# A change to a kernel

A Trainium2 kernel in Tile. Each change is traced through the code before it is run; then its result is given, and at the end why.

## The inputs

From the reference program:

~~~python
D_MODEL = 1024
BATCH = 1
SEQ = 1024
DEPTH = 2
DEC_BATCH = 1
DEC_SEQ = 512
PAST_LEN = 128
GRID_W = 64
BLOCK = 128
EPS = 1e-6
ROPE_THETA = 10000.0
A_HEADS = 8
A_KV_HEADS = 2
A_HEAD_DIM = 64
A_GROUP = A_HEADS // A_KV_HEADS
A_WIDTH = A_HEADS * A_HEAD_DIM
A_KV_WIDTH = A_KV_HEADS * A_HEAD_DIM
B_HEADS = 4
B_KEY_DIM = 64
B_VAL_DIM = 128
RET_CHUNK = 128
B_QK_WIDTH = B_HEADS * B_KEY_DIM
B_V_WIDTH = B_HEADS * B_VAL_DIM
C_HEADS = 16
C_KV_HEADS = 2
C_HEAD_DIM = 64
C_GROUP = C_HEADS // C_KV_HEADS
C_WIDTH = C_HEADS * C_HEAD_DIM
C_KV_WIDTH = C_KV_HEADS * C_HEAD_DIM
WINDOW = 128
REL_BUCKETS = 32
REL_MAX_DIST = 128
AB_SPLITS = [A_WIDTH, A_KV_WIDTH, A_KV_WIDTH, A_WIDTH, B_QK_WIDTH, B_QK_WIDTH, B_V_WIDTH, B_V_WIDTH]
AB_IN = sum(AB_SPLITS)
AB_OUT = A_WIDTH + B_V_WIDTH
C_IN = 2 * C_WIDTH + 2 * C_KV_WIDTH
C_OUT = C_WIDTH
N_EVEN = (DEPTH + 1) // 2
N_ODD = DEPTH // 2
kernel_name = 'hybrid_axial_retention_window_encoder'
F32 = jnp.float32
def setup_inputs(seed: int = 0) -> dict:
    key = jax.random.key(seed)
    ks = jax.random.split(key, 12)
    nrm = jax.random.normal
    base_decay = np.log(-np.log(1.0 - 2.0 ** (-5.0 - np.arange(B_HEADS)))).astype(np.float32)
    return {
        'x_prompt': nrm(ks[0], (BATCH, SEQ, D_MODEL), F32),
        'x_sample': nrm(ks[1], (DEC_BATCH, DEC_SEQ, D_MODEL), F32),
        'norm_g': 1.0 + 0.02 * nrm(ks[2], (DEPTH, D_MODEL), F32),
        'w_in_ab': nrm(ks[3], (N_EVEN, D_MODEL, AB_IN), F32) * (D_MODEL ** -0.5),
        'qk_norm_a': 1.0 + 0.02 * nrm(ks[4], (N_EVEN, 2, A_HEAD_DIM), F32),
        'ret_decay': jnp.asarray(base_decay) + 0.05 * nrm(ks[5], (N_EVEN, 2, B_HEADS), F32),
        'w_out_ab': nrm(ks[6], (N_EVEN, AB_OUT, D_MODEL), F32) * (AB_OUT ** -0.5),
        'w_in_c': nrm(ks[7], (N_ODD, D_MODEL, C_IN), F32) * (D_MODEL ** -0.5),
        'sink_c': 0.5 * nrm(ks[8], (N_ODD, C_HEADS), F32),
        'w_out_c': nrm(ks[9], (N_ODD, C_OUT, D_MODEL), F32) * (C_OUT ** -0.5),
        'rel_bias': 0.5 * nrm(ks[10], (REL_BUCKETS, C_HEADS), F32),
        'final_norm': 1.0 + 0.02 * nrm(ks[11], (D_MODEL,), F32),
    }
def setup_inputs(seed=0):
    import zlib
    import numpy as np
    out = dict(_drawn_inputs(seed))
    spreads = {}
    factors = {'norm_g': 3.317, 'qk_norm_a': 8.0, 'sink_c': 64.0, 'final_norm': 8.002}
    for name, (base, spread) in spreads.items():
        noise = np.random.default_rng([zlib.crc32(name.encode()), seed]).standard_normal(out[name].shape)
        drawn = base * np.exp(spread * noise) if base else spread * noise
        out[name] = __import__('jax').numpy.asarray(drawn.astype(out[name].dtype))
    for name, factor in factors.items():
        out[name] = (out[name] * factor).astype(out[name].dtype)
    return out
~~~

## The kernel

This version passes the check below. Parts that the changes do not touch are left out, as marked.

~~~python
import numpy as np
import concourse.bass as bass
import concourse.tile as tile
from concourse import mybir
from concourse.masks import make_identity
from concourse._compat import with_exitstack
F32 = mybir.dt.float32
F32R = mybir.dt.float32r
AF = mybir.ActivationFunctionType
ALU = mybir.AluOpType
AX = mybir.AxisListType
PSUM = bass.MemoryType.PSUM
DRAM = bass.MemoryType.DRAM
P = 128
D = 1024
KT = D // P
NB = 12
SEQS = ((0, 8), (8, 12))
NG = 3
GB = 4
CW = 256
ORDER = (2, 0, 1)
BLOCKS = tuple(t * GB + j for t in ORDER for j in range(GB))
PAIRS = tuple(b // 2 for b in BLOCKS[::2])
EPS = 1e-6
PRE_A = 23
POST_A = 2
LAG_B = 4
RATE_C, RATE_T = 3.40, 3.40
NEG = -1e30
@with_exitstack
def trunk_kernel(ctx, tc, x, xT, wab, woab, wc, woc, gT, qkg, ret, sink, relb, fng,
                 ropeA, ropeB, dist, kdist, qdist, onehot, wmask, out_p0, out_p1, out_s):
    nc = tc.nc
    dma = nc.sync.dma_start
    const = ctx.enter_context(tc.tile_pool(name="const", bufs=1))
    xp = ctx.enter_context(tc.tile_pool(name="xp", bufs=1))
    wp = ctx.enter_context(tc.tile_pool(name="wp", bufs=1))
    st = ctx.enter_context(tc.tile_pool(name="st", bufs=1))
    wk = ctx.enter_context(tc.tile_pool(name="wk", bufs=1))
    pp = ctx.enter_context(tc.tile_pool(name="pp", bufs=1, space=PSUM))
    dr = ctx.enter_context(tc.tile_pool(name="dr", bufs=1, space=DRAM))
    BUFS = dict(E=12, S4=3, S2=3, H=4, Q=8, T=2, O=2)
    SIZE = dict(E=512, S4=1024, S2=512, H=512, Q=512, T=512, O=512)
    def buf(tag, name, n=None, dt=F32):
        t = wk.tile([P, SIZE[tag]], dt, tag=tag, name=name, bufs=BUFS[tag])
        return t if n is None else t[:, :n]
    def ps_s(name):
        return pp.tile([P, 512], F32, tag="s", name=name, bufs=5)
    def ps_t(name):
        return pp.tile([P, 512], F32, tag="s", name=name, bufs=5)
    ring = dict(all=[0, 1, 2], fill=[0, 1, 2], out=[0, 1, 2], i=0)
    def ps_p(name, use="fill"):
        free = ring[use]
        ring["i"] = next(i % 3 for i in range(ring["i"] + 1, ring["i"] + 4) if i % 3 in free)
        return pp.tile([P, 512], F32, tag=f"pj{ring['i']}", name=name, bufs=1)
    def ps_any(name):
        return ps_p(name, "all")
    def small(name, n, bufs=2):
        return st.tile([P, n], F32, tag=name, name=name, bufs=bufs)
    order = mybir.DependencyInfo(mybir.DependencyClass.NoSync, mybir.DependencyReason.DATA)
    pace = dict(after=None, marks=[], lag=5)
    def mark(i):
        pace["marks"].append(i.ins.name)
    def paced(fn):
        m = pace["marks"]
        pace["after"] = m[-1 - pace["lag"]] if len(m) > pace["lag"] else None
        fn()
        pace["after"] = None
    def mm(ps, lhsT, rhs, start, stop):
        i = nc.tensor.matmul(ps, lhsT=lhsT, rhs=rhs, start=start, stop=stop)
        if pace["after"] is not None:
            tc.add_manual_dep(i.ins, pace["after"], order, reason="a filler keeps to its place in the pipeline")
            pace["after"] = None
        return i
    def bcast(ap, n):
        return bass.AP(ap.tensor, ap.offset, [[0, P], [1, n]])
    def rstd_of(ss, n, width, r=None):
        ms = small("ms", 8, 3)[:, :width]
        nc.vector.tensor_scalar(ms, ss, 1.0 / n, EPS, ALU.mult, ALU.add)
        if r is None:
            r = small("rstd", 8, 4)[:, :width]
        nc.gpsimd.tensor_tensor(r, ms, nhalf[:, :width], ALU.pow)
        return r
    def scale_pool(o, i, s):
        nc.gpsimd.tensor_scalar(o, i, s, 1.0, ALU.mult, ALU.mult)
    def split(hi, lo, src, scale, pool=False):
        if scale is None:
            nc.scalar.activation(hi, src, AF.Copy)
            nc.vector.tensor_tensor(lo, src, hi.bitcast(F32), ALU.subtract)
        else:
            if pool:
                scale_pool(hi, src, scale)
            else:
                nc.scalar.activation(hi, src, AF.Copy, scale=scale)
            nc.vector.scalar_tensor_tensor(lo, src, scale, hi.bitcast(F32), ALU.mult, ALU.subtract)
    X = {}
    def new_x(k, t):
        for s in "hl":
            X[s, k, t] = xp.tile([P, 512], F32R, tag=f"x{s}{k}{t}", name=f"x{s}{k}{t}")
    def split_x(src, k, t, scale, pool=False):
        new_x(k, t)
        split(X["h", k, t], X["l", k, t], src, scale, pool)
    def load_w(arr, c, tag, lo=None, hook=None, ks=range(KT), raws=None):
        ts = {}
        for i in (k // 2 for k in ks[::2]):
            if raws is None:
                raw = wp.tile([P, 2 * CW], F32, tag="wraw", name="wraw", bufs=2)
                dma(out=raw, in_=arr[c, :, 2 * i:2 * i + 2, :].rearrange("p k n -> p (k n)"))
            else:
                raw = raws[i]
            w = wp.tile([P, 2, 2 * CW], F32R, tag=tag, name=tag, bufs=4)
            nc.gpsimd.tensor_scalar(w[:, 0, :], raw, 1.0, 1.0, ALU.mult, ALU.mult)
            (lo or nc.gpsimd).tensor_tensor(w[:, 1, :], raw, w[:, 0, :].bitcast(F32), ALU.subtract)
            ts[i] = w
            if hook is not None:
                hook(i)
        def get(s, k, a=0, n=CW):
            o = (k % 2) * CW + a
            return ts[k // 2][:, s, o:o + n]
        return get
    def proj_tm_k(ps, w, b, k, ks=range(KT)):
        t, o = b // GB, (b % GB) * P
        xh, xl = X["h", k, t][:, o:o + P], X["l", k, t][:, o:o + P]
        mm(ps, xh, w(0, k), k == ks[0], False)
        mm(ps, xh, w(1, k), False, False)
        mm(ps, xl, w(0, k), False, k == ks[-1])
    def proj_tm(ps, w, b, ks=range(KT)):
        for k in ks:
            proj_tm_k(ps, w, b, k, ks)
    def proj_pair(w, b, name):
        ps = ps_any(name)
        for j in range(2):
            proj_tm(ps[:, j * CW:(j + 1) * CW], w, b + j)
        return ps
    def proj_fm_k(ps, w, a, t, k, ks=range(KT)):
        mm(ps, w(0, k, a, P), X["h", k, t], k == ks[0], False)
        mm(ps, w(0, k, a, P), X["l", k, t], False, False)
        mm(ps, w(1, k, a, P), X["h", k, t], False, k == ks[-1])
    def transpose(o, i):
        return nc.tensor.transpose(o, i, ident)
    def sumsq(src, acc):
        junk = buf("O", "junk", src.shape[-1])
        nc.scalar.activation(junk, src, AF.Square, accum_out=acc)
    def block_rstd(parts, r=None):
        ss = small("ss", 4, 4)[:, :len(parts)]
        for i, p in enumerate(parts):
            sumsq(p, ss[:, i:i + 1])
        tot = small("ssum", 1, 4)
        nc.vector.tensor_reduce(tot, ss, AX.X, ALU.add)
        return rstd_of(tot, D, 1, r)
    def to_x(blocks, t, layer):
        for k in range(KT):
            ps = ps_t("trx")
            for j in range(GB):
                transpose(ps[:, j * P:(j + 1) * P], blocks[j][k // 4][:, (k % 4) * P:(k % 4 + 1) * P])
            split_x(ps, k, t, g_sb[:, layer * KT + k:layer * KT + k + 1])
    def load_block(src, name, tag="E"):
        hs = []
        for i in range(2):
            h = buf(tag, f"{name}{i}")
            dma(out=h, in_=src[:, i * 512:(i + 1) * 512])
            hs.append(h)
        return hs
    stored, gated, owed = {}, set(), []
    def settle():
        while owed:
            owed.pop(0)()
    def gate_pieces(w, j, k, t, gd, od, scale):
        ps = ps_p("psg")
        for kk in range(KT):
            proj_fm_k(ps, w, j * P, t, kk)
            if kk == 3:
                settle()
            if kk < KT - 1:
                yield
        with tc.high_priority():
            if scale is None:
                th = z = buf("T", "th")
                src = ps
            else:
                src = z = buf("T", "gz")
                nc.vector.tensor_tensor(z, ps, scale(t), ALU.mult)
                th = buf("T", "th")
            nc.scalar.activation(th, src, AF.Tanh, scale=0.5)
            if scale is None:
                nc.vector.scalar_tensor_tensor(z, th, 1.0, src, ALU.add, ALU.mult)
            else:
                nc.gpsimd.tensor_scalar(th, th, 1.0, 1.0, ALU.add, ALU.mult)
                nc.gpsimd.tensor_tensor(z, th, z, ALU.mult)
        if stored.get((id(od), k, t)) == GB:
            o = buf("T" if scale is None else "Q", "go")
            dma(out=o, in_=od[k][t])
            gated.add((id(gd), k, t))
            def product():
                nc.gpsimd.tensor_tensor(z, z, o, ALU.mult)
                dma(out=gd[k][t], in_=z)
            owed.append(product)
        else:
            dma(out=gd[k][t], in_=z)
        yield
    def gate_stream(warr, c0, gd, od, chunks, scale=None):
        for c in chunks:
            w = load_w(warr, c0 + c, "wg")
            for t in ORDER:
                for j in range(2):
                    yield from gate_pieces(w, j, 2 * c + j, t, gd, od, scale)
        settle()
    class Fill:
        def __init__(self, gen, rate):
            self.gens, self.rate, self.acc = [gen], rate, 0.0
        def step(self):
            self.acc += self.rate
            while self.acc >= 1.0:
                self.acc -= 1.0
                paced(self.one)
        def one(self):
            while self.gens:
                try:
                    return next(self.gens[0])
                except StopIteration:
                    self.gens.pop(0)
        def rest(self):
            while self.gens:
                self.one()
    def stage(name):
        s = wp.tile([P, 2, 2 * CW], F32R, tag="wg", name=name, bufs=4)
        return s[:, 0, :].bitcast(F32), s[:, 1, :].bitcast(F32)
    def mix_fm(t, ks, od, gd):
        for k in ks:
            o, g = stage("mo")
            if (id(gd), k, t) in gated:
                dma(out=o, in_=gd[k][t])
            else:
                dma(out=o, in_=od[k][t])
                dma(out=g, in_=gd[k][t])
                nc.gpsimd.tensor_tensor(o, o, g, ALU.mult)
            split_x(o, k, t, 0.5)
            yield
    def out_proj_fm(t, warr, ks, res, dst, finish, prev, lo, keep=False):
        acc = buf("T", "acc")
        ys = []
        for c in range(4):
            w = load_w(warr, c, "w", lo, None, ks)
            for a in range(2):
                k = 2 * c + a
                y, sq = (buf("Q", "y"), stage("sq")[0]) if keep else stage("y")
                dma(out=y, in_=res(k))
                ys.append(y)
                ps = ps_p("pso")
                for kk in ks:
                    proj_fm_k(ps, w, a * P, t, kk, ks)
                    if kk != ks[-1]:
                        yield
                for side in ahead[:1] + (prev or []):
                    next(side, None)
                nc.vector.tensor_tensor(y, ps, y, ALU.add)
                if not keep:
                    dma(out=dst[k][t], in_=y)
                nc.scalar.activation(sq if k else acc, y, AF.Square)
                if k:
                    nc.gpsimd.tensor_tensor(acc, acc, sq, ALU.add)
                yield
        dg, one = stage("dg")
        nc.gpsimd.memset(one[:, :P], 1.0)
        ps = ps_s("ssq")
        for j in range(GB):
            mm(ps[:, j:j + 1], acc[:, j * P:(j + 1) * P], one[:, 0:1], True, True)
        r = rstd_of(ps[:, :GB], D, GB)
        ps = ps_s("R")
        for j in range(GB):
            nc.vector.tensor_scalar(dg[:, j * P:(j + 1) * P], ident, r[:, j:j + 1], None, ALU.mult)
            mm(ps[:, j * P:(j + 1) * P], one[:, :P], dg[:, j * P:(j + 1) * P], True, True)
        rb = buf("T", "rb")
        nc.scalar.activation(rb, ps, AF.Copy)
        yield
        def fin():
            for k in range(KT):
                y = ys[k]
                if not keep:
                    y = stage("yn")[0] if prev is None else buf("Q", "yn")
                    dma(out=y, in_=dst[k][t])
                finish(t, k, y, rb)
                yield
        if prev is None:
            late.append(fin())
        else:
            yield from fin()
    late, ahead = [], []
    def drain(gens):
        while gens:
            for _ in gens.pop():
                pass
    def out_proj(t, warr, ks, res, finish):
        def fetch(c):
            raws = {}
            for i in (k // 2 for k in ks[::2]):
                raws[i] = buf("E", "wraw")
                dma(out=raws[i], in_=warr[c, :, 2 * i:2 * i + 2, :].rearrange("p k n -> p (k n)"))
            return raws
        def convert(c, raws):
            return load_w(warr, c, "wg" if c % 2 else "w", nc.vector, None, ks, raws)
# ... lines 303 to 306 left out
        for c in range(4):
            w = ws[c]
            if c < 3:
                with tc.high_priority():
                    ws.append(convert(c + 1, raws))
                    raws = fetch(c + 2) if c < 2 else None
            for j in range(GB):
                ps = ps_any("pso")[:, :CW]
                proj_tm(ps, w, t * GB + j, ks)
                sl = x1[j][c // 2][:, (c % 2) * CW:(c % 2 + 1) * CW]
                with tc.high_priority():
                    nc.vector.tensor_tensor(sl, ps, sl, ALU.add)
        finish(t, x1)
    def scratch(name):
        return [[dr.tile([P, 512], F32, name=f"{name}{k}{t}")[:] for t in range(NG)] for k in range(KT)]
    o_ab, g_ab, o_c, g_c = scratch("oab"), scratch("gab"), scratch("oc"), scratch("gc")
    x1_d = {b: dr.tile([P, D], F32, name=f"x1d{b}")[:] for b in range(GB, 2 * GB)}
    x1T_d, x2T_d = scratch("x1T"), scratch("x2T")
    q_d = [[dr.tile([P, CW], F32, name=f"qd{g}_{b}")[:] for b in range(NB)] for g in range(2)]
    tabq_d = dr.tile([P, 1024], F32, name="tabqd")[:].rearrange("p (f b d) -> p f b d", f=2, b=8)
    brow_d = dr.tile([16, 512], F32, name="browd")[:]
    btab_d = dr.tile([16, P, 512], F32, name="btabd")[:]
    sp_d = {(n, g, i): dr.tile([P, 1024 if i == 0 else 512], F32, name=f"sp{n}{g}{i}")[:]
            for n in ("ak", "av", "ch", "cl", "cv") for g in range(2) for i in range(2)}
    ident = const.tile([P, P], F32, name="ident")
    make_identity(nc, ident)
    nhalf = const.tile([P, 8], F32, name="nhalf")
    nc.vector.memset(nhalf, -0.5)
    g_sb = const.tile([P, 3 * KT], F32, name="g_sb")
    lg = const.tile([P, 8], F32, name="lg")
    kdec = const.tile([P, 8], F32, name="kdec")
    cdec = const.tile([P, 8], F32, name="cdec")
    sink_s = const.tile([P, 16], F32, name="sink_s")
    rs = const.tile([P, NB], F32, name="rs")
    nc.vector.memset(rs, 0.0)
    def fetch_xt(t, k):
        xt = buf("Q", "xt")
        dma(out=xt, in_=xT[k][:, t * 512:(t + 1) * 512])
        return xt
    def load_xt(t, k, xt=None):
        split_x(fetch_xt(t, k) if xt is None else xt, k, t, g_sb[:, k:k + 1], t == 2)
    def block_stats(t):
        for b in range(t * GB, t * GB + GB):
            block_rstd(load_block(x[b], "xb", "H"), rs[:, b:b + 1])
# ... lines 351 to 353 left out
    for i in range(KT // 2):
        raws.append(buf("E", "wraw"))
        dma(out=raws[i], in_=wab[4, :, 2 * i:2 * i + 2, :].rearrange("p k n -> p (k n)"))
        xts += [fetch_xt(0, 2 * i), fetch_xt(0, 2 * i + 1)]
# ... lines 358 to 362 left out
    def rope_table(i):
        tab = buf("S4", "tab").rearrange("p (f b d) -> p f b d", f=2, b=8)
        dma(out=tab, in_=ropeA)
        qk = buf("E", "qkg_s", 128)
        dma(out=qk, in_=bcast(qkg[i:i + 1], 128))
        if i == 0:
            nc.vector.tensor_scalar(qk, qk, 0.125, None, ALU.mult)
        for f in range(2):
            nc.vector.tensor_tensor(tab[:, f], tab[:, f], qk[:, f * 64:f * 64 + 64].unsqueeze(1)
                                    .to_broadcast([P, 8, 64]), ALU.mult)
        return tab
    def rope_norm(z, tb, nh, pos, tab):
# ... lines 375 to 381 left out
        for f in range(2):
            nc.gpsimd.tensor_tensor(
                tb[:, :, :, f * 32:f * 32 + 32], z[:, :, :, (1 - f) * 32:(2 - f) * 32],
                sinb[:, :, f * 32:f * 32 + 32].unsqueeze(2).to_broadcast([P, 2, nh, 32]), ALU.mult)
        nc.vector.tensor_tensor(z, z, cosb.unsqueeze(2).to_broadcast([P, 2, nh, 64]), ALU.mult)
        nc.vector.tensor_tensor(z, z, tb, ALU.add)
    def seq_tiles(dt, *names):
        return [[buf("S4", n + "0", None, dt), buf("S2", n + "1", None, dt)] for n in names]
    def at(pair, b):
        return pair[0][:, b * P:(b + 1) * P] if b < 8 else pair[1][:, (b - 8) * P:(b - 7) * P]
    def group(pair, t):
        return pair[0][:, t * 512:(t + 1) * 512] if t < 2 else pair[1]
    def spill(pair, name):
        for i in range(2):
            dma(out=sp_d[name, 1, i], in_=pair[i].bitcast(F32))
    def unspill(pair, name, i):
        nc.gpsimd.dma_start(out=pair[i], in_=sp_d[name, 1, i])
    kv_raw = []
    for t in range(NG):
        pss = [(ps_any if t == 1 and j < 3 else ps_s)("pskv")[:, :CW] for j in range(GB)]
        for k in range(KT):
            for j in range(GB):
                proj_tm_k(pss[j], wkv, t * GB + j, k)
        for j in range(0, GB, 2):
            z = buf("E", "zkv")
            for i in range(2):
                nc.scalar.activation(z[:, i * CW:(i + 1) * CW], pss[j + i], AF.Copy)
            kv_raw.append(z.rearrange("p (b s h d) -> p b s h d", b=2, s=2, h=2))
        block_stats(t)
    dma(out=tabq_d, in_=rope_table(0))
# ... lines 412 to 431 left out
    def q_late(p):
        z, tb = buf("E", "zq"), buf("H", "tbq")
        for j in range(2):
            dma(out=z[:, j * CW:(j + 1) * CW], in_=q_d[0][2 * p + j])
        tab = buf("Q", "tabs", 256).rearrange("p (f b d) -> p f b d", f=2, b=2)
        pos = (2 * p) % 8
        dma(out=tab, in_=tabq_d[:, :, pos:pos + 2, :])
        rope_norm(z.rearrange("p (b h d) -> p b h d", b=2, h=4), tb, 4, 0, tab)
        for j in range(2):
            dma(out=q_d[0][2 * p + j], in_=z[:, j * CW:(j + 1) * CW])
    def kv_pair(p):
        z = kv_raw[p]
        for j in range(2):
            nc.scalar.activation(z[:, j], z[:, j], AF.Copy, scale=rs[:, 2 * p + j:2 * p + j + 1])
        k = z[:, :, 0]
        rope_norm(k, buf("H", "tbk", 256), 2, (2 * p) % 8, rk)
    def kv_group(t):
# ... lines 449 to 454 left out
        for i in range(2):
            r0, r1 = 64 * i, 64 - 64 * i
            split(ks[i][r0:r0 + 64], ks[i][r1:r1 + 64], pt[r0:r0 + 64], None)
            for p in range(2):
                v = kv_raw[t * 2 + p][:, :, 1, i, :]
                vb = vs[i][:, p * CW:(p + 1) * CW].rearrange("p (b s d) -> p b s d", b=2, s=2)
                nc.scalar.activation(vb[:, :, 0], v, AF.Copy)
                nc.vector.tensor_tensor(vb[:, :, 1], v, vb[:, :, 0].bitcast(F32), ALU.subtract)
            for n, v in (("ak", ks[i]), ("av", vs[i])):
                dma(out=group((sp_d[n, i, 0], sp_d[n, i, 1]), t), in_=v.bitcast(F32))
    dma(out=lg, in_=bcast(ret, 8))
# ... lines 466 to 468 left out
    dma(out=kd_s, in_=kdist)
    nc.vector.tensor_tensor(kdec, kd_s, lg, ALU.mult)
    nc.scalar.activation(kdec, kdec, AF.Exp)
    nc.scalar.activation(cdec, lg, AF.Exp, scale=float(P))
    dma(out=sink_s, in_=bcast(sink, 16))
    dist_s = buf("T", "dist_s", 256).rearrange("p (a i) -> p a i", a=2)
    dma(out=dist_s, in_=dist)
    qd_s = buf("T", "qd_s", 256).rearrange("p (a i) -> p a i", a=2)
    dma(out=qd_s, in_=qdist)
# ... lines 478 to 483 left out
    for p in range(NB // 2):
        for _ in range(8):
            next(q0)
        kv_pair(p)
        if p % 2:
            kv_group(p // 2)
    ropeb = buf("S4", "ropeb").rearrange("p (f b d) -> p f b d", f=2, b=8)
    dma(out=ropeb, in_=ropeB)
    qdec = buf("S4", "qdec").rearrange("p (h a i) -> p h a i", h=4, a=2)
    for h in range(4):
        for i in range(2):
            nc.scalar.activation(qdec[:, h, i], qd_s[:, i], AF.Exp, scale=lg[:, 4 * i + h:4 * i + h + 1])
    def v4(t):
        return t.rearrange("p (b i) -> p b i", b=GB)
    def b_proj(w, b0):
        zs = []
        for j in range(0, GB, 2):
            ps = proj_pair(w, b0 + j, "psb")
            z = buf("E", "z")
            for i in range(2):
                nc.scalar.activation(z[:, i * CW:(i + 1) * CW], ps[:, i * CW:(i + 1) * CW], AF.Copy,
                                     scale=rs[:, b0 + j + i:b0 + j + i + 1])
            zs.append(z.rearrange("p (b d) -> p b d", b=2))
        return zs
    bmarks = []
    def retention(h, w, b0, b1):
        n = b1 - b0
        stt = buf("S4" if n == 8 else "S2", "stt").rearrange("p (b e) -> p b e", e=P)
        nc.gpsimd.memset(stt[0:64, 0, :], 0.0)
        nc.gpsimd.memset(stt[64:128, n - 1, :], 0.0)
        kvs = [ps_s("kv").rearrange("p (b e) -> p b e", e=P) for _ in range(n // GB)]
        parts = list(range(0, n, GB))
        tiles = []
        for i0 in parts:
# ... lines 518 to 520 left out
            for j in range(0, GB, 2):
                z = zs[j // 2]
                cosb, sinb = (ropeb[:, f, i0 + j:i0 + j + 2, :] for f in range(2))
                for i in range(2):
                    zi = z[:, :, i * 64:(i + 1) * 64]
                    nc.vector.tensor_tensor(ta[:, j:j + 2, i * 64:i * 64 + 64], zi, cosb, ALU.mult)
                    for f in range(2):
                        nc.gpsimd.tensor_tensor(
                            tb[:, j:j + 2, i * 64 + f * 32:i * 64 + f * 32 + 32], zi[:, :, (1 - f) * 32:(2 - f) * 32],
                            sinb[:, :, f * 32:f * 32 + 32], ALU.mult)
# ... lines 531 to 540 left out
            qT, kT = v4(buf("H", "qT")), v4(buf("H", "kT"))
            nc.gpsimd.memset(kT[64:128], 0.0)
            nc.scalar.activation(qT, pt, AF.Copy)
            nc.scalar.activation(kT[0:64], pt[64:128], AF.Copy)
# ... lines 545 to 549 left out
            for j in range(GB):
                mm(kvs[i0 // GB][:, j, :], kfb[:, j, :], vs[j], True, True)
                i = mm(pss[:, j, :], kT[:, j, :], qT[:, j, :], True, True)
            bmarks.append(i.ins.name)
            sT = v4(buf("E", "sT"))
            nc.vector.scalar_tensor_tensor(sT, pss, 0.125, mrel[:, h].unsqueeze(1).to_broadcast([P, GB, P]),
                                           ALU.mult, ALU.mult)
            tiles.append((vs, qfb, sT))
        return lambda: retain(h, b0, n, parts, tiles, stt, kvs)
    def retain(h, b0, n, parts, tiles, stt, kvs):
# ... lines 560 to 565 left out
        for i0, (vs, qfb, sT) in zip(parts, tiles):
# ... lines 567 to 579 left out
            for j in range(GB):
                transpose(v4(pt)[:, j, :], on[:, j, :])
            oT = buf("H", "oT")
            nc.scalar.activation(oT, pt, AF.Copy)
            dma(out=o_ab[4 + h][(b0 + i0) // GB], in_=oT)
            stored[id(o_ab), 4 + h, (b0 + i0) // GB] = GB
    def bias_table():
        oh = buf("H", "oh")
        dma(out=oh[:32], in_=onehot)
        rb = buf("H", "rb", 16)
        dma(out=rb[:32], in_=relb)
        wm = buf("H", "wm")
        dma(out=wm[:16], in_=wmask)
        pb = ps_s("pb")
        mm(pb[:16], rb[:32], oh[:32], True, True)
        nc.vector.tensor_tensor(wm[:16], pb[:16], wm[:16], ALU.add)
        dma(out=brow_d, in_=wm[:16])
        dma(out=btab_d, in_=bass.AP(brow_d.tensor, brow_d.offset, [[512, 16], [0, P], [1, 512]]))
    tail = lambda: None
    for h in range(4):
        w = ws[h]
        if h < 3:
            ws.append(load_w(wab, h + 1, "w" if h % 2 else "wg"))
        for (b0, b1) in SEQS:
            tail, last = retention(h, w, b0, b1), tail
            last()
            if 1 <= 2 * h + (b0 > 0) <= NB // 2:
                q_late(PAIRS[2 * h + (b0 > 0) - 1])
    class Back:
        def __init__(self, eget, n, vget, od, k0, t, j, gd):
            self.n, self.eget, self.vget, self.od, self.k0, self.t, self.j = n, eget, vget, od, k0, t, j
            self.e, self.gd = {}, gd
            self.po = None
        def T(self, kb):
            pt = ps_t("pte")
            for h in range(4):
                i = transpose(pt[:, h * P:(h + 1) * P], self.eget(h, kb))
            mark(i)
            self.e[kb] = eh, el = buf("H", "eh", None, F32R), buf("H", "el", None, F32R)
            split(eh, el, pt, None)
        def PV(self, kb):
            if kb == 0:
                self.po = ps_p("po", "out")
            po = self.po
            eh, el = self.e[kb]
            mm(po, self.vget(kb), eh, kb == 0, False)
            mm(po, self.vget(kb), el, False, kb == self.n - 1)
            if kb < self.n - 1:
                return
            with tc.high_priority():
                self.evac(po)
        def evac(self, po):
            lo = buf("O", "olo")[:64].rearrange("p (h q) -> p h q", h=4)
            nc.scalar.activation(lo, po[64:128].rearrange("p (h q) -> p h q", h=4), AF.Copy)
            oT = buf("O", "oT", 256).rearrange("p (a q) -> p a q", a=2)
            pov = po[0:64].rearrange("p (a c q) -> p a c q", a=2, c=2)
            lov = lo.rearrange("p (a c) q -> p a c q", c=2)
            for c in range(2):
                nc.vector.tensor_tensor(oT[64 * c:64 * c + 64], pov[:, :, c, :], lov[:, :, c, :], ALU.add)
            if self.gd is not None:
                return self.mix(oT)
            for a in range(2):
                dma(out=self.od[self.k0 + a][self.t][:, self.j * P:(self.j + 1) * P], in_=oT[:, a, :])
                key = id(self.od), self.k0 + a, self.t
                stored[key] = stored.get(key, 0) + 1
        def mix(self, oT):
            g = buf("Q", "gq", 256) if self.od is o_ab else stage("gq")[0][:, :256]
            g = g.rearrange("p (a q) -> p a q", a=2)
            sl = slice(self.j * P, (self.j + 1) * P)
            for a in range(2):
                dma(out=g[:, a, :], in_=self.gd[self.k0 + a][self.t][:, sl])
            nc.gpsimd.tensor_tensor(oT, oT, g, ALU.mult)
            for a in range(2):
                k = self.k0 + a
                if self.j == 0:
                    new_x(k, self.t)
                split(X["h", k, self.t][:, sl], X["l", k, self.t][:, sl], oT[:, a, :], 0.5)
    def pipeline(units, prep, front, cap, frees, rate, fill, hook, before=None):
        n = len(units)
        st_ = dict(u=0, gen=None, live=0)
        ctxs, backs, pend = {0: prep(units[0])}, {}, []
        def advance():
            u = st_["u"]
            if u >= n:
                return False
            if st_["gen"] is None:
                st_["gen"] = front(units[u], ctxs.pop(u))
                if u + 1 < n:
                    ctxs[u + 1] = prep(units[u + 1])
                st_["need"] = next(st_["gen"])
            if st_["live"] + st_["need"] > cap:
                return False
            st_["live"] += st_["need"]
            try:
                st_["need"] = next(st_["gen"])
            except StopIteration as e:
                backs[u] = e.value
                st_["u"], st_["gen"] = u + 1, None
            return True
        credit = 0.0
        for u in range(n):
            while u not in backs:
                advance()
                if before is not None and backs:
                    before()
                    before = None
            back = backs.pop(u)
            for kb in range(back.n):
                back.T(kb)
                st_["live"] -= frees(kb, back.n)
                credit = min(credit + rate(back.n), 4.0)
                while credit >= 1.0 and advance():
                    credit -= 1.0
                fill.step()
                for f in pend:
                    f()
                pend = [lambda bk=back, kb=kb: bk.PV(kb)]
                if kb == 0:
                    hook(units[u])
        for f in pend:
            f()
    def prep_a(u):
        g, b = u
        qd = buf("Q", "qd")
        q4 = qd.rearrange("p (h c d) -> p h c d", h=4, c=2)
        for c in range(2):
            dma(out=q4[:, :, c, :], in_=q_d[g][b].rearrange("p (h d) -> p h d", h=4))
        pt = ps_t("ptq")
        for h in range(4):
            transpose(pt[:, h * P:(h + 1) * P], qd[:, h * P:(h + 1) * P])
        qh, ql = buf("Q", "qh", None, F32R), buf("Q", "ql", None, F32R)
        split(qh, ql, pt, None)
        return qh, ql
    R = []
    def rbuild():
        R.extend((buf("S4", "R0"), buf("S2", "R1")))
        ones = buf("H", "ones", P)
        nc.vector.memset(ones, 1.0)
        for t in range(NG):
            ps = ps_s("R")
            dg = buf("T", "dg")
            for j in range(GB):
                b = t * GB + j
                nc.vector.tensor_scalar(dg[:, j * P:(j + 1) * P], ident, rs[:, b:b + 1], None, ALU.mult)
                mm(ps[:, j * P:(j + 1) * P], ones, dg[:, j * P:(j + 1) * P], True, True)
            nc.scalar.activation(group(R, t), ps, AF.Copy)
    def fill_a():
        yield from q_pieces_a(1, load_w(wab, 6, "w"), rq1, True)
        rbuild()
        bias_table()
        yield from gate_stream(wab, 7, g_ab, o_ab, (2, 3, 1, 0), lambda t: group(R, t))
    kv_a = {}
    def load_a(name, g, b):
        i = 0 if b < 8 else 1
        if (name, g, i) not in kv_a:
            kv_a[name, g, i] = buf(("S4", "S2")[i], name, None, F32R)
            nc.gpsimd.dma_start(out=kv_a[name, g, i], in_=sp_d[name, g, i])
        return kv_a[name, g, i]
    def front_a(u, ctx):
# ... lines 739 to 743 left out
        K = load_a("ak", g, b)
# ... lines 745 to 747 left out
        for h in range(4):
            yield nh
            ss = []
            nm2 = small("nm2", 2, 4)
            for c in range(nh):
# ... lines 753 to 756 left out
                nc.vector.tensor_reduce(nm2[:, c:c + 1] if nh == 2 else nm[:, h:h + 1], s, AX.X, ALU.max, negate=True)
                ss.append(s)
                if c < nh - 1:
                    yield 0
            if nh == 2:
                nc.vector.tensor_tensor(nm[:, h:h + 1], nm2[:, 0:1], nm2[:, 1:2], ALU.min)
            eh = [buf("E", "e") for c in range(nh)]
            for c in range(nh):
                nc.scalar.activation(eh[c], ss[c], AF.Exp, bias=nm[:, h:h + 1], accum_out=l[:, h, c:c + 1])
            if nh == 2:
                nc.vector.tensor_tensor(rl[:, h:h + 1], l[:, h, 0:1], l[:, h, 1:2], ALU.add)
# ... lines 768 to 770 left out
            for c in range(nh):
                scale_pool(eh[c], eh[c], rl[:, h:h + 1])
            es.append(eh)
        return Back(lambda h, kb: es[h][kb // 4][:, (kb % 4) * P:(kb % 4 + 1) * P], s1 - s0,
                    lambda kb: load_a("av", g, b)[:, kb * P:(kb + 1) * P], o_ab, 2 * g, t, j,
                    g_ab if g == 1 and t < 2 else None)
    def fin_fm(t, k, y, rb):
        nc.gpsimd.tensor_tensor(y, y, rb, ALU.mult)
        split_x(y, k, t, g_sb[:, KT + k:KT + k + 1])
    KS_A = (0, 1, 4, 5, 6, 7, 2, 3)
    def hook_a(u):
        g, b = u
        if g == 1 and b in (BLOCKS[GB], BLOCKS[2 * GB]):
            t = 2 if b == BLOCKS[GB] else 0
            if t == 2:
                late.clear()
                fill.rest()
                fill.rate = 2.00
            drain(ahead)
            if t:
                drain([mix_fm(t, KS_A, o_ab, g_ab)])
            ahead.append(mix_fm(0 if t else 1, KS_A[:6], o_ab, g_ab))
            fill.gens.append(out_proj_fm(t, woab, KS_A, lambda k: xT[k][:, t * 512:(t + 1) * 512], x1T_d, fin_fm,
                                         None if t else late, None))
    rq1 = buf("S4", "tab").rearrange("p (f b d) -> p f b d", f=2, b=8)
    dma(out=rq1, in_=tabq_d)
    ring.update(fill=[0, 1], out=[2])
    fill = Fill(fill_a(), 240 / 110.0)
    def begin():
        for _ in range(PRE_A):
            fill.one()
        tail()
        for _ in range(POST_A):
            fill.one()
    pipeline([(g, b) for g in range(2) for b in BLOCKS], prep_a, front_a, BUFS["E"],
             lambda kb, n: 4 if kb % 4 == 3 else 0, lambda n: 2.0, fill, hook_a, begin)
    drain(ahead)
    fill.rest()
    ring.update(fill=[0, 1, 2], out=[0, 1, 2])
    def norm_ab(t, x1):
        for j, hs in enumerate(x1):
            for i in range(2):
                dma(out=x1_d[t * GB + j][:, i * 512:(i + 1) * 512], in_=hs[i])
            r = block_rstd([hs[0], hs[1][:, :CW], hs[1][:, CW:]])
            for h in hs:
                scale_pool(h, h, r)
        x1_ab.extend(x1)
# ... lines 818 to 832 left out
    for i in (1, 0):
        KH, KL, V = seq_tiles(F32R, "KH", "KL", "V")
# ... lines 835 to 848 left out
    def q_pieces(w, j, t, qst):
        ps = ps_p("psq")
        for k in range(KT):
            proj_fm_k(ps, w, j * P, t, k)
            if k < KT - 1:
                yield
        for e in range(2):
            r0, r1 = 64 * e, 64 - 64 * e
            q = qst[2 * j + e]
            split(q[r0:r0 + 64], q[r1:r1 + 64], ps[r0:r0 + 64], 0.125)
        yield
    k_c, v_c = {0: (KH, KL)}, {0: (V,)}
    qs = {}
    bias_c = {}
    class FillC:
        def __init__(self):
            self.gates, self.cur, self.acc, self.more = gate_stream(wc, 5, g_c, o_c, range(4)), iter(()), 0.0, []
        def fill_set(self, n):
            if n < 4 * NG:
                c, t = n // NG, ORDER[n % NG]
                if n % NG == 0:
                    self.w = load_w(wc, 1 + c, "w")
                qs[n] = [buf("Q", f"qs{h}", None, F32R) for h in range(4)]
            for j in range(2):
                if n < 4 * NG:
                    yield from q_pieces(self.w, j, t, qs[n])
                if n > 0:
                    for _ in range(9):
                        if next(self.gates, self) is not self:
                            yield
        def start(self, n):
            for _ in self.cur:
                pass
            self.cur = self.fill_set(n)
            self.rate = RATE_C if n < 11 else RATE_T
        def step(self):
            self.acc += self.rate
            while self.acc >= 1.0:
                self.acc -= 1.0
                paced(self.one)
        def one(self):
            if next(self.cur, self) is self:
                while self.more and next(self.more[0], self) is self:
                    self.more.pop(0)
        def rest(self):
            for _ in self.cur:
                pass
            while self.more:
                self.one()
    fillc = FillC()
    fillc.start(0)
    def prep_c(u):
        pass
    def load_bias(c):
        if c not in bias_c:
            bias_c[c] = [buf("E", "bias", 384) for h in range(4)]
            for h in range(4):
                dma(out=bias_c[c][h], in_=bass.AP(btab_d.tensor, btab_d.offset + (4 * c + h) * P * 512 + 127,
                                                  [[511, P], [1, 384]]))
    def load_c(c, names, out):
        if c // 2 not in out:
            out[c // 2] = seq_tiles(F32R, *names)
            for i in range(2):
                for pair, n in zip(out[c // 2], names):
                    unspill(pair, n, i)
        return out[c // 2]
    def vget_c(c, kb):
        return at(load_c(c, ("cv",), v_c)[0], kb)
    def front_c(u, ctx):
        c, b = u
        t, j = b // GB, b % GB
        if j == 0:
            fillc.start(c * NG + ORDER.index(t) + 1)
        load_bias(c)
        KH, KL = load_c(c, ("ch", "cl"), k_c)
        bias = bias_c[c]
        s0, s1 = (0, 8) if b < 8 else (8, 12)
        k0, k1 = max(b - 1, s0), min(b + 2, s1)
        nk = (k1 - k0) * P
        bo = (k0 - b + 1) * P
        mx, nm, l, se, rl = (small(n, 8 if n == "l" else 4) for n in ("mx", "nm", "l", "se", "rl"))
        yield 4
        es = [buf("E", "ec", 384) for h in range(4)]
        i = 0 if b < 8 else 1
        rr = slice((k0 - 8 * i) * P, (k1 - 8 * i) * P)
        for h in range(4):
            s = ps_s("sc")[:, :nk]
            q = qs[c * NG + ORDER.index(t)][h][:, j * P:(j + 1) * P]
            mm(s, q, KH[i][:, rr], True, False)
            mm(s, q, KL[i][:, rr], False, True)
            nc.vector.tensor_tensor_reduce(es[h][:, :nk], s, bias[h][:, bo:bo + nk], 1.0,
                                           sink_s[:, 4 * c + h:4 * c + h + 1], ALU.add, ALU.max, mx[:, h:h + 1])
            if h % 2:
                p = slice(h - 1, h + 1)
                nc.vector.tensor_scalar(nm[:, p], mx[:, p], -1.0, None, ALU.mult)
                for a in (h - 1, h):
                    nc.scalar.activation(es[a][:, :nk], es[a][:, :nk], AF.Exp, bias=nm[:, a:a + 1],
                                         accum_out=l[:, a:a + 1])
                nc.vector.tensor_tensor(se[:, p], sink_s[:, 4 * c + h - 1:4 * c + h + 1], nm[:, p], ALU.add)
                nc.scalar.activation(se[:, p], se[:, p], AF.Exp)
                nc.vector.tensor_tensor(l[:, p], l[:, p], se[:, p], ALU.add)
                nc.vector.reciprocal(rl[:, p], l[:, p])
                for a in (h - 1, h):
                    scale_pool(es[a][:, :nk], es[a][:, :nk], rl[:, a:a + 1])
            if h < 3:
                yield 0
        return Back(lambda h, kb: es[h][:, kb * P:(kb + 1) * P], k1 - k0, lambda kb: vget_c(c, k0 + kb), o_c, 2 * c, t, j,
                    g_c if (c, t) == (3, 1) else None)
    def fin_out(t, k, y, rb):
        nc.vector.scalar_tensor_tensor(y, y, g_sb[:, 2 * KT + k:2 * KT + k + 1], rb, ALU.mult, ALU.mult)
        dma(out=(out_p0, None, out_s)[t][k], in_=y)
    KS_C = tuple(range(KT))
    def hook_c(u):
        c, b = u
        if c == 3 and b in (BLOCKS[GB], BLOCKS[2 * GB]):
            t = 2 if b == BLOCKS[GB] else 0
            for _ in fillc.gates:
                pass
            if t == 2:
                late.clear()
            drain(ahead)
            drain([mix_fm(t, KS_C if t else KS_C[6:], o_c, g_c)])
            ahead.append(mix_fm(0 if t else 1, KS_C[:6], o_c, g_c))
            fillc.more.append(out_proj_fm(t, woc, KS_C, lambda k: x1T_d[k][t], x2T_d, fin_out, None if t else late, nc.vector, t == 0))
    pipeline([(c, b) for c in range(4) for b in BLOCKS], prep_c, front_c, BUFS["E"] - 4,
             lambda kb, n: 4 if kb == n - 1 else 0, lambda n: 3.5, fillc, hook_c)
    drain(ahead)
    fillc.rest()
    fn = buf("S4", "fn")
    dma(out=fn, in_=bcast(fng, D))
    def fin_c(t, x2):
        for j, hs in enumerate(x2):
            r = block_rstd([hs[0], hs[1][:, :CW], hs[1][:, CW:]])
            nc.gpsimd.tensor_tensor(hs[0], hs[0], fn[:, :512], ALU.mult)
            nc.vector.scalar_tensor_tensor(hs[1], hs[1], r, fn[:, 512:], ALU.mult, ALU.mult)
            nc.scalar.activation(hs[0], hs[0], AF.Copy, scale=r)
            for i, h in enumerate(hs):
                dma(out=out_p1[j][:, i * 512:(i + 1) * 512], in_=h)
    out_proj(1, woc, KS_C, lambda b: x1_d[b], fin_c)
def _constants():
    perm = np.concatenate([np.arange(0, 64, 2), np.arange(1, 64, 2)])
    f16 = (10000.0 ** (-np.arange(16) / 16)).astype(np.float32)
    f32 = (10000.0 ** (-np.arange(32) / 32)).astype(np.float32)
    pos = np.arange(1024)
    angA = np.concatenate([(pos // 64).astype(np.float32)[:, None] * f16,
                           (pos % 64).astype(np.float32)[:, None] * f16], axis=1)
    angB = pos.astype(np.float32)[:, None] * f32
    def table(a):
        a = a.astype(np.float64)
        c, s = np.cos(a), np.sin(a)
        t = np.stack([np.concatenate([c, c], 1), np.concatenate([-s, s], 1)]).astype(np.float32)
        return np.ascontiguousarray(t.reshape(2, 8, P, 64).transpose(2, 0, 1, 3))
# ... lines 1001 to 1014 left out
def _chunks(w, cols):
    w = w[:, cols] if cols is not None else w
    n = w.shape[1] // CW
    return np.ascontiguousarray(w.reshape(KT, P, n, CW).transpose(2, 1, 0, 3))
def kernel(x_prompt, x_sample, norm_g, w_in_ab, qk_norm_a, ret_decay, w_out_ab, w_in_c, sink_c, w_out_c,
           rel_bias, final_norm):
    import concourse.bacc as bacc
    from concourse.bass_utils import run_bass_kernel_spmd
    A = np.asarray
    perm, consts = _constants()
    r = np.arange
    qa, ka, va, ga, qb, kb, vb, gb = 0, 512, 640, 768, 1280, 1536, 1792, 2304
    cols = []
    for h in range(4):
        cols += [qb + 64 * h + perm, kb + 64 * h + perm, vb + 128 * h + r(128)]
    cols += [ka + perm, ka + 64 + perm, va + r(128)]
    for h in range(8):
        cols.append(qa + 64 * h + perm)
    cols += [ga + r(512), gb + r(512)]
    cols = np.concatenate(cols)
# ... lines 1035 to 1056 left out
    for name in ["x", "xT", "wab", "woab", "wc", "woc", "gT", "qkg", "ret", "sink", "relb", "fng",
# ... lines 1058 to 1060 left out
        args.append(nc.dram_tensor(f"in_{name}", a.shape, mybir.dt.from_np(a.dtype), kind="ExternalInput").ap())
    for n, shape in (("out_p0", (KT, P, 512)), ("out_p1", (GB, P, D)), ("out_s", (KT, P, 512))):
        args.append(nc.dram_tensor(n, shape, F32, kind="ExternalOutput").ap())
    with tile.TileContext(nc, schedule_with_timeline_sim=True) as tc:
        trunk_kernel(tc, *args)
    res = run_bass_kernel_spmd(nc, [arrays], core_ids=[0])
# ... lines 1067 to 1070 left out
~~~

## The check

Each version is built for the chip and then run in the instruction-level simulator with its race detector on. The run must end, and the outputs must be finite and agree with the reference within bounds. A version can fail by a data race, a semaphore race, a deadlock, NaN or inf, wrong values, a read of memory that it has not written, or a refusal by the build. The simulator fills memory that was never written with NaN and refuses most reads of bytes that still belong to an earlier tile. Tile gives a tile its slot at its first write; tiles of one tag take their slots in the order in which the code first writes them, while other ready work may be reordered; a deadlock over slots is found when the kernel is built.

## Change 1, to the kernel above

~~~diff
--- before.py
+++ after.py
@@ -229,8 +229,8 @@
     def mix_fm(t, ks, od, gd):
         for k in ks:
             o, g = stage("mo")
-            if (id(gd), k, t) in gated:
-                dma(out=o, in_=gd[k][t])
+            if gd is None or (id(gd), k, t) in gated:
+                dma(out=o, in_=(od if gd is None else gd)[k][t])
             else:
                 dma(out=o, in_=od[k][t])
                 dma(out=g, in_=gd[k][t])
@@ -611,6 +611,8 @@
             self.e, self.gd = {}, gd
             self.po = None
         def T(self, kb):
+            if kb == 1 and self.gd is not None:
+                self.load_gates()
             pt = ps_t("pte")
             for h in range(4):
                 i = transpose(pt[:, h * P:(h + 1) * P], self.eget(h, kb))
@@ -638,17 +640,23 @@
                 nc.vector.tensor_tensor(oT[64 * c:64 * c + 64], pov[:, :, c, :], lov[:, :, c, :], ALU.add)
             if self.gd is not None:
                 return self.mix(oT)
+            self.store(oT)
+        def store(self, oT):
             for a in range(2):
                 dma(out=self.od[self.k0 + a][self.t][:, self.j * P:(self.j + 1) * P], in_=oT[:, a, :])
                 key = id(self.od), self.k0 + a, self.t
                 stored[key] = stored.get(key, 0) + 1
+        def load_gates(self):
+            g = buf("Q" if self.od is o_ab else "O", "gq", 256)
+            self.g = g.rearrange("p (a q) -> p a q", a=2)
+            for a in range(2):
+                dma(out=self.g[:, a, :], in_=self.gd[self.k0 + a][self.t][:, self.j * P:(self.j + 1) * P])
         def mix(self, oT):
-            g = buf("Q", "gq", 256) if self.od is o_ab else stage("gq")[0][:, :256]
-            g = g.rearrange("p (a q) -> p a q", a=2)
             sl = slice(self.j * P, (self.j + 1) * P)
-            for a in range(2):
-                dma(out=g[:, a, :], in_=self.gd[self.k0 + a][self.t][:, sl])
-            nc.gpsimd.tensor_tensor(oT, oT, g, ALU.mult)
+            if self.od is o_c and (self.k0, self.t) != (6, 1):
+                nc.gpsimd.tensor_tensor(oT, oT, self.g, ALU.mult)
+                return self.store(oT)
+            nc.vector.tensor_tensor(oT, oT, self.g, ALU.mult)
             for a in range(2):
                 k = self.k0 + a
                 if self.j == 0:
@@ -872,10 +880,9 @@
             for j in range(2):
                 if n < 4 * NG:
                     yield from q_pieces(self.w, j, t, qs[n])
-                if n > 0:
-                    for _ in range(9):
-                        if next(self.gates, self) is not self:
-                            yield
+                for _ in range(9):
+                    if next(self.gates, self) is not self:
+                        yield
         def start(self, n):
             for _ in self.cur:
                 pass
@@ -953,7 +960,7 @@
             if h < 3:
                 yield 0
         return Back(lambda h, kb: es[h][:, kb * P:(kb + 1) * P], k1 - k0, lambda kb: vget_c(c, k0 + kb), o_c, 2 * c, t, j,
-                    g_c if (c, t) == (3, 1) else None)
+                    g_c)
     def fin_out(t, k, y, rb):
         nc.vector.scalar_tensor_tensor(y, y, g_sb[:, 2 * KT + k:2 * KT + k + 1], rb, ALU.mult, ALU.mult)
         dma(out=(out_p0, None, out_s)[t][k], in_=y)
@@ -967,8 +974,8 @@
             if t == 2:
                 late.clear()
             drain(ahead)
-            drain([mix_fm(t, KS_C if t else KS_C[6:], o_c, g_c)])
-            ahead.append(mix_fm(0 if t else 1, KS_C[:6], o_c, g_c))
+            drain([mix_fm(t, KS_C if t else KS_C[6:], o_c, None)])
+            ahead.append(mix_fm(0 if t else 1, KS_C[:6], o_c, None))
             fillc.more.append(out_proj_fm(t, woc, KS_C, lambda k: x1T_d[k][t], x2T_d, fin_out, None if t else late, nc.vector, t == 0))
     pipeline([(c, b) for c in range(4) for b in BLOCKS], prep_c, front_c, BUFS["E"] - 4,
              lambda kb, n: 4 if kb == n - 1 else 0, lambda n: 3.5, fillc, hook_c)
~~~

### Trace

**Step 1. The diff, hunk by hunk.**
- `mix_fm`: with `gd is None` one DMA reads `od[k][t]` into `o`; the other stage tile `g` stays unwritten on that path.
- `Back.T`: at `kb == 1` with a `gd`, `load_gates()` is called before the transposes.
- `evac`/`store`: the store loop becomes a method.
- `load_gates`: the gate tile `gq` moves from `mix` to an earlier place. Its tag is "Q" when `od is o_ab`, otherwise "O" (before, it came from `stage`, tag "wg"). Two DMAs of [128,128] fill it.
- `mix`: for `o_c` other than `(k0, t) == (6, 1)` the product is made on GpSimd and stored to `o_c`; otherwise VectorE multiplies and `split` writes X.
- `fill_set`: gates are pulled in set 0 too.
- `front_c`: every Back receives `g_c`.
- `hook_c`: both `mix_fm` calls pass `None`.
- `BUFS` and `SIZE` are not altered: `O=2`, `O=512`.

**Step 2. `mix_fm` with None.** Question: are the gated products in `o_c` before they are read? At unit (3, BLOCKS[4]) the hook mixes t=2 for k 0..7 and queues t=0 for k 0..5. All c=3, t=2 units come before this unit in the loop. The last one's pending `PV` runs after `fill.step()` and before `hook(units[u])` in the `kb == 0` iteration, so its store is already traced. For t=0, k 0..5 come from c 0..2, also traced. At (3, BLOCKS[8]) `KS_C[6:]` gives k 6 and 7 of t=0, traced likewise. Then t=1, k 0..5 is queued, and k 6, 7 of t=1 are written straight into X by `mix`. No tile is read before its write. The unwritten `g` half is not read on this path: `split_x(o, ...)` reads only `o`.

**Step 3. Does `kb == 1` always occur, and is the gate written by then?** In C, `k1 - k0` is 2 at sequence edges (b=0, 7, 8, 11) and 3 elsewhere, so `self.g` is always set. In A, n is 8 or 4.

For A, `gd` is set only for g=1 and t<2. The first such unit is BLOCKS[4], and `hook_a` runs at `kb == 0` with `fill.rest()`, draining every gate. `T(1)` follows it. The gate for k=2, 3 is therefore traced before `load_gates`.

**Step 4. Gate count in C.** `gate_pieces` yields 7 times for kk 0..6 and once at the end, 8 pulls for one (k, t). A (c, t) pair takes 16. Each set now pulls 2 × 9 = 18. Set 0 gives 18, covering pieces 0..15 of group 0. After set 5, 108 against 96. The stream of 192 ends in set 10 (198). `front_c` at `j == 0` calls `fillc.start(n + 1)`, whose `for _ in self.cur: pass` finishes set n before any unit of group n reaches its Back. Since nothing of (c, t) has then been stored, `stored.get(...) == GB` is false and the `else` line writes `gd[k][t]`. The DRAM read in `load_gates` comes after that write, and Tile orders it.

**Step 5. Engine legality.** `oT` and `self.g` are SBUF tiles starting at partition 0, [128, 2, 128] fp32. Both GpSimd and VectorE may read them, and no PSUM operand reaches GpSimd. VectorE's two SBUF inputs start in the same quadrant. This closes.

**Step 6. Slots of tag "O" in C.** Question: how many "O" tiles live at once? For one unit, `T(1)` calls `buf("O", "gq", 256)`; the slot is taken at the DMA that fills it. Then the last `PV` calls `evac`:
- `lo = buf("O", "olo")`, first written by `nc.scalar.activation(lo, ...)`;
- `oT = buf("O", "oT", 256)`, first written by `nc.vector.tensor_tensor(oT[64 * c:...], pov, lov, ALU.add)` with c=0.

Take the first unit, c=0, b=8 (BLOCKS starts with t=2): s0=8, k0=8, k1=10, n=2. Trace order: T(0); T(1) with `gq` DMAs; PV(0); then T(0) of the next unit, and PV(1) with `lo`, `oT`. The next unit's `gq` comes only at its T(1), later. So the first writes of the tag run gq, lo, oT.

The tag has 2 slots. `gq` holds one and `lo` the other, once earlier "O" tiles of the A phase are released. `oT` needs a third, or a release of one of those two.

**Step 7. Can `gq` or `lo` be released before `oT` is written?** `gq` is last read by `tensor_tensor(oT, oT, self.g, ALU.mult)`, which reads `oT` and so needs both adds done. `lo` is read by the two adds; both write `oT`. Therefore each release waits for an instruction that needs `oT` to have a slot, and `oT`'s slot waits for one of the releases. The cycle is closed.

Could reordering rescue it? Same-tag first writes stay in code order, so `gq`'s DMA cannot slip behind `oT`. The product needs all of `oT` and `gq`; the obstacle is the stated order. `with tc.high_priority()` around `evac` changes priority, not slots. The slice `t[:, :256]` does not halve a slot: `buf` makes a [P, 512] tile and `bufs=BUFS["O"]` is 2.

Before the change, `gq` in C was a `stage` tile of tag "wg", and only `lo` and `oT` were in "O", which fits 2.

**Step 8. Remaining places.** In A `gq` remains in "Q" (8 slots), allocated at T(1) and held until `evac`. In its phase the units put only `lo`, `oT` in "O", as 2 slots allow. The earlier `gq` lengthens pressure on "Q", shared with `qd`, `qh`, `ql` and `yn`; part of that use lies in `out_proj_fm`, and it does not alter the verdict. The left-out parts do not contain `evac`, `mix` or `buf`.

**Step 9. Weighing.** Data order, gate counts and operands hold. The slot demand of "O" in the C phase does not: three tiles mutually dependent in two slots, at the very first C unit, on every schedule. The forecast is that the build finds a deadlock over slots, with `oT` waiting for `gq` or `olo` and those waiting for `oT`.

Verdict before the run: it deadlocks (chance of passing: 3 in 100).

### Result

The version deadlocked.

~~~text
DeadlockException: Deadlock detected!
Tile ch1_14109 (needed by I-14114, InstDMACopy from kernel.py::398) is waiting for a slot of tag 'S2' of pool 'wk' (bufs=3); all of that tag's slots are held by KH1_11082, KL1_11084, V1_11086.
Tile ch0_14108 (needed by I-14112, InstDMACopy from kernel.py::398) is waiting for a slot of tag 'S4' of pool 'wk' (bufs=3); all of that tag's slots are held by KH0_11081, KL0_11083, V0_11085.
Tile wraw_12069 (needed by I-12070, InstDMACopy from kernel.py::109) is waiting for a slot of tag 'wraw' (without tag= or offset=, a tile's tag is its name) of pool 'wp' (bufs=2); all of that tag's slots are held by wraw_12059, wraw_12064.
Tile wg_12061 (needed by I-12062, InstTensorScalarPtr from kernel.py::113) is waiting for a slot of tag 'wg' (without tag= or offset=, a tile's tag is its name) of pool 'wp' (bufs=4); all of that tag's slots are held by wg_11187, wg_11192, wg_11197, wg_11202.
Tile oT_11517 (needed by I-11518, InstTensorTensor from kernel.py::640) is waiting for a slot of tag 'O' of pool 'wk' (bufs=2); all of that tag's slots are held by gq_11403, olo_11515.
Tile psq_11622 (needed by I-11623, InstMatmult from kernel.py::71) is waiting for a slot of tag 'pj2' of pool 'pp' (bufs=1); all of that tag's slots are held by po_11467.
Tile psg_11670 (needed by I-11671, InstMatmult from kernel.py::71) is waiting for a slot of tag 'pj0' of pool 'pp' (bufs=1); all of that tag's slots are held by po_11544.
Tile eh_11744 (needed by I-11746, InstActivation from kernel.py::89) is waiting for a slot of tag 'H' of pool 'wk' (bufs=4); all of that tag's slots are held by eh_11615, eh_11723, el_11616, el_11724.
If the tiles on a line above must be live at the same time, raise bufs= for their tag or give some of them another tag.
  line 1071, in kernel: with tile.TileContext(nc, schedule_with_timeline_sim=True) as tc:
~~~

## Trying a fix

Steps 6 and 7 found it. In the message `oT_11517`, for the add at line 640, waits for tag 'O' (bufs=2), held by `gq_11403` and `olo_11515`. The lines for 'pj0', 'pj2', 'H', 'wg', 'wraw', 'S4' and 'S2' are likely tailbacks of that wait.

~~~diff
--- before.py
+++ after.py
@@ -648,5 +648,8 @@
                 stored[key] = stored.get(key, 0) + 1
         def load_gates(self):
-            g = buf("Q" if self.od is o_ab else "O", "gq", 256)
+            if self.od is o_ab:
+                g = buf("Q", "gq", 256)
+            else:
+                g = wp.tile([P, 2 * CW], F32, tag="wraw", name="gq", bufs=2)[:, :256]
             self.g = g.rearrange("p (a q) -> p a q", a=2)
             for a in range(2):
~~~

Tag 'O' again carries only `olo` and `oT`. In code order one `gq` is live at a time, and `load_w` converts each `wraw` before the next, so two slots hold both and SBUF use stays the same. Remaining risks are the earlier `gq` in 'Q' during A, which counts to about 7 of 8 slots, and the 'pj' rings, whose alignment moved with the gates of set 0. Both look likely to hold. Chance of passing: 82 in 100.

The patched version passed the check.

The run confirms that the patched version builds and passes the simulator's check; it was not run on a chip. The patch cures the fault. While a C unit's `gq` is live it holds one of the two "wraw" slots, so `load_w` has the other slot alone for its raw tiles. Outside the C units, "O" is not only for `olo` and `oT`: `junk = buf("O", "junk", src.shape[-1])` takes it too.

## Why change 1 failed

The deciding rule is stated with the check: tiles of one tag are first written in code order, so a tile that needs a slot cannot go round the holders. If every holder is freed only by work that needs that tile, no schedule exists. Before the change the C gate tile came from `stage("gq")`, in tag "wg", and was taken only for c=3, t=1, when the gates were done.

On a chip. The build stops while the instructions are being ordered, so no program exists and nothing reaches a chip.

The trace in hindsight. The trace's verdict was right. Steps 6 and 7 hold and decided it. Step 8's sentence that the left-out parts do not contain `buf` holds for its definition but is unsupported for its calls: tiles such as `ta`, `tb` and `kfb` are made in lines that are not printed. Step 8 also left open the pressure on "Q" from A's earlier `gq`. The patched version keeps that tile, and `go`, in "Q" and built, so eight slots were enough for that order. The gate counts of step 4 recount: 16 pulls per group, 18 per set, 108 against 96 after set 5, 198 against 192 in set 10.

To carry over. When a change takes a scratch tile earlier or under another tag, list every tile of that tag alive until the last consumer and compare with `bufs`. If all the slots are held and every holder is freed only by instructions that need the next tile of the same tag, the build deadlocks.
